# A change to a kernel

A Trainium2 kernel in Tile. Each change is traced through the code before it is run; then its result is given, and at the end why.

## The inputs

From the reference program:

~~~python
D_MODEL = 2048
BATCH = 1
SEQ = 256
DEPTH = 2
N_MIXERS = 3
PLE_DIM = 256
FFN_DIM = ((8 * D_MODEL + 3 * 256 - 1) // (3 * 256)) * 256
RMS_EPS = 1e-6
ROPE_THETA = 500000.0
NEG_INF = -1e30
FORCED_SCORE = 1e9
SSD_INNER = 2 * D_MODEL
SSD_HEAD_DIM = 64
SSD_HEADS = SSD_INNER // SSD_HEAD_DIM
SSD_GROUPS = 8
SSD_STATE = 128
SSD_CONV = 4
SSD_CHUNK = 128
SSD_CONV_DIM = SSD_INNER + 2 * SSD_GROUPS * SSD_STATE
SSD_PROJ = SSD_INNER + SSD_CONV_DIM + SSD_HEADS
LRU_WIDTH = D_MODEL
LRU_BLOCK_DIM = 256
LRU_BLOCKS = LRU_WIDTH // LRU_BLOCK_DIM
LRU_CONV = 4
LRU_C = 8.0
NSA_HEAD_DIM = 128
NSA_HEADS = D_MODEL // NSA_HEAD_DIM
NSA_KV_GROUPS = 4
NSA_HPG = NSA_HEADS // NSA_KV_GROUPS
NSA_QDIM = NSA_HEADS * NSA_HEAD_DIM
NSA_KVDIM = NSA_KV_GROUPS * NSA_HEAD_DIM
NSA_PROJ = NSA_QDIM + 6 * NSA_KVDIM + 3 * NSA_HEADS
ROT_DIM = NSA_HEAD_DIM // 4
CMP_LEN = 32
CMP_STRIDE = 16
SEL_LEN = 64
SEL_TOPK = 16
WINDOW = 512
Q_BLOCK = 128
N_NSA = DEPTH // N_MIXERS
~~~

The reference program's inputs, by name, type and shape:

~~~text
x: float32 [1, 256, 2048]
p: float32 [2, 1, 256, 256]
positions: int32 [1, 256]
norm_mix: float32 [2, 2048]
norm_ffn: float32 [2, 2048]
norm_ple: float32 [2, 2048]
w_ple_up: float32 [2, 256, 2048]
w_ple_gate: float32 [2, 2048, 2048]
w_ffn_in: float32 [2, 2048, 11264]
w_ffn_out: float32 [2, 5632, 2048]
norm_final: float32 [2048]
ssd_in_proj: float32 [1, 2048, 10304]
ssd_conv_w: float32 [1, 4, 6144]
ssd_conv_b: float32 [1, 6144]
ssd_dt_bias: float32 [1, 64]
ssd_a_log: float32 [1, 64]
ssd_d: float32 [1, 64]
ssd_norm: float32 [1, 4096]
ssd_out_proj: float32 [1, 4096, 2048]
lru_in_proj: float32 [1, 2048, 4096]
lru_conv_w: float32 [1, 4, 2048]
lru_conv_b: float32 [1, 2048]
lru_wa: float32 [1, 8, 256, 256]
lru_ba: float32 [1, 2048]
lru_wx: float32 [1, 8, 256, 256]
lru_bx: float32 [1, 2048]
lru_a_param: float32 [1, 2048]
lru_out_proj: float32 [1, 2048, 2048]
nsa_in_proj: float32 [0, 2048, 5168]
nsa_cmp_pe: float32 [0, 2, 32, 128]
nsa_cmp_w1: float32 [0, 2, 4096, 128]
nsa_cmp_w2: float32 [0, 2, 128, 128]
nsa_out_proj: float32 [0, 2048, 2048]
~~~

## The kernel

This version passes the check below.

~~~python
from collections import deque
from contextlib import ExitStack
import numpy as np
import concourse.bass as bass
import concourse.tile as tile
from concourse import mybir
from concourse._compat import with_exitstack
from concourse.masks import make_identity
F32 = mybir.dt.float32
F32R = mybir.dt.float32r
I32 = mybir.dt.int32
AF = mybir.ActivationFunctionType
ALU = mybir.AluOpType
P = 128
T = 256
D = 2048
KT = D // P
FFN = 5632
EPS = 1e-6
PW = 512
NB = PW // P
KG = 2
NCOPY = 30
COPY = 64 * 256 + 576
RUN = 16
_VEC = {}
_n = 0
for _name, _w in (
    ("norm_mix", 32), ("norm_ffn", 32), ("norm_ple", 32), ("norm_final", 16),
    ("ssd_cw", 4 * 48), ("ssd_cb", 48), ("ssd_norm", 32), ("ssd_d", 32),
    ("lru_cw", 64), ("lru_cb", 16), ("lru_ba", 16), ("lru_bx", 16), ("lru_ap", 16),
    ("dt_bias", 1), ("a_log", 1),
):
    _VEC[_name] = _n
    _n += _w
NVEC = _n
class Trunk:
    def __init__(self, ctx, tc):
        self.tc, self.nc = tc, tc.nc
        nc = self.nc
        pool = lambda name, bufs, **kw: ctx.enter_context(tc.tile_pool(name=name, bufs=bufs, **kw))
        self.const = pool("const", 1)
        self.act = pool("act", 48)
        self.wraw = pool("wraw", 5)
        self.wsp = pool("wsp", 4)
        self.tmp = pool("tmp", 2)
        self.ssd = pool("ssd", 2)
        self.dram = pool("dram", 1, space=bass.MemoryType.DRAM)
        self.ps = pool("ps", 8, space=bass.MemoryType.PSUM)
        self.side = deque()
        self.credit = 0.0
        self.last_table = None
        self.post = deque()
        c = self.const
        self.ident = c.tile([P, P], F32, name="ident")
        make_identity(nc, self.ident)
        self.ones = c.tile([P, P], F32, name="ones")
        nc.vector.memset(self.ones, 1.0)
        self.warm = c.tile([P, 1], F32, name="warm")
        nc.scalar.activation(self.warm, self.ones[:, :1], AF.Identity)
        self.vecs = c.tile([P, NVEC], F32, name="vecs")
        self.h = c.tile([P, KT, T], F32, name="h")
    def vec(self, name, i=0):
        o = _VEC[name] + i
        return self.vecs[:, o:o + 1]
    def table(self, out, in_, func, **kw):
        i = self.nc.scalar.activation(out, in_, func, **kw).ins
        if self.last_table is not None:
            self.tc.add_manual_dep(
                i, self.last_table.name,
                mybir.DependencyInfo(mybir.DependencyClass.NoSync, mybir.DependencyReason.DATA),
                reason="table order")
        self.last_table = i
    def behind(self, i, other):
        self.tc.add_manual_dep(
            i.ins, other.ins.name,
            mybir.DependencyInfo(mybir.DependencyClass.NoSync, mybir.DependencyReason.DATA),
            reason="place in the queue")
    def move(self, out, in_):
        self.behind(self.nc.sync.dma_start(out, in_), self.last_load)
    def bank(self):
        return self.ps.tile([P, 512], F32, name="bank", tag="bank")
    @staticmethod
    def advance(queue):
        while queue:
            try:
                next(queue[0])
                return
            except StopIteration:
                queue.popleft()
    def pump(self, n):
        self.credit = min(self.credit + n, n + 1)
        while self.credit >= 1:
            self.credit -= 1
            self.advance(self.side)
    def drain_post(self):
        while self.post:
            self.advance(self.post)
    def drain_side(self):
        while self.side:
            self.advance(self.side)
    def split(self, src):
        nc = self.nc
        x = self.act.tile([P, 2 * T], F32R, name="x", tag="a")
        nc.scalar.copy(x[:, :T], src)
        nc.vector.tensor_tensor(x[:, T:], src, x[:, :T].bitcast(F32), ALU.subtract)
        return x
    def split_scaled(self, src, w):
        nc = self.nc
        x = self.act.tile([P, 2 * T], F32R, name="x", tag="a")
        nc.scalar.activation(x[:, :T], src, AF.Copy, scale=w)
        nc.vector.scalar_tensor_tensor(x[:, T:], src, w, x[:, :T].bitcast(F32), ALU.mult, ALU.subtract)
        return x
    def total(self, b, t=None):
        nc = self.nc
        s = self.tmp.tile([P, T], F32, name="s", tag="s", bufs=3)
        nc.scalar.copy(s, b[:, T:])
        if t is None:
            t = self.tmp.tile([P, T], F32, name="t", tag="t", bufs=7)
        nc.vector.tensor_tensor(t, b[:, :T], s, ALU.add)
        return t
    def totals(self, banks):
        return [self.total(b) for b in banks]
    def scaled(self, t, r):
        self.nc.vector.tensor_tensor(t, t, r, ALU.mult)
        return t
    def square_add(self, acc, src, first, after=None, adder=None):
        nc = self.nc
        q = acc if first else self.tmp.tile([P, T], F32, name="q", tag="q")
        i = nc.scalar.activation(q, src, AF.Square).ins
        if after is not None:
            self.tc.add_manual_dep(
                i, after.name,
                mybir.DependencyInfo(mybir.DependencyClass.NoSync, mybir.DependencyReason.DATA),
                reason="not before")
        if not first:
            (adder or nc.vector).tensor_tensor(acc, acc, q, ALU.add)
    def rstd(self, acc, n, out, wait=4, last=False):
        nc = self.nc
        yield
        yield
        b = self.bank()
        for i, a in enumerate(acc):
            for c in range(2):
                nc.tensor.matmul(b[:, c:c + 1], a[:, c * P:(c + 1) * P], self.ones[:, 0:1],
                                 start=c + i == 0, stop=i == len(acc) - 1, skip_group_check=True)
        st = lambda name, dt=F32: self.tmp.tile([P, 2], dt, name=name, tag=name)
        v, t, hv = st("rs_v"), st("rs_t"), st("rs_h")
        nc.vector.tensor_scalar(v, b[:, 0:2], 1.0 / n, EPS, ALU.mult, ALU.add)
        nc.vector.tensor_scalar(hv, v, -0.5, None, ALU.mult)
        y = st("rs_y", I32)
        cur = y.bitcast(F32)
        if last:
            self.table(t, v, AF.Sqrt)
            nc.vector.reciprocal(cur, t)
        else:
            g = st("rs_g", I32)
            nc.vector.tensor_scalar(g, v.bitcast(I32), 1, None, ALU.logical_shift_right)
            nc.vector.tensor_scalar(y, g, -1, 0x5F3759DF, ALU.mult, ALU.add)
        for i in range(1 if last else 3):
            nc.vector.tensor_tensor(t, cur, cur, ALU.mult)
            nc.vector.tensor_tensor(t, t, hv, ALU.mult)
            nxt = st(f"rs_y{i % 2}")
            nc.vector.scalar_tensor_tensor(nxt, t, 1.5, cur, ALU.add, ALU.mult)
            cur = nxt
        for _ in range(wait):
            yield
        b2 = self.bank()
        for c in range(2):
            nc.tensor.transpose(b2[:, c * P:(c + 1) * P], cur[:, c:c + 1].to_broadcast([P, P]), self.ident)
        if last:
            out.append(b2[:, :T])
        else:
            r = self.tmp.tile([P, T], F32, name="r", tag="r", bufs=3)
            nc.scalar.copy(r, b2[:, :T])
            out.append(r)
    def weights(self, w, width=PW, kt=KG, also=None, single=False):
        nc = self.nc
        raw = self.wraw.tile([P, kt, width], F32, name="raw", tag="raw")
        if also:
            also()
        if not single:
            self.last_load = nc.sync.dma_start(raw, w)
        n = 1 if single else max(1, 1024 // width)
        for k in range(0, kt, n):
            hi = self.wsp.tile([P, n, width], F32R, name="hi", tag="hi")
            lo = self.wsp.tile([P, n, width], F32R, name="lo", tag="lo")
            src = raw[:, k:k + n, :]
            if single:
                nc.sync.dma_start(src, w[:, k:k + 1, :])
            self.last_hi = nc.scalar.copy(hi, src).ins
            nc.vector.tensor_tensor(lo, src, hi.bitcast(F32), ALU.subtract)
            yield [(hi[:, i, :], lo[:, i, :]) for i in range(n)]
    def panel(self, w, xs, pump=1.4, kt=KG, nb=NB, pre=None, post=True, apart=False):
        nc = self.nc
        banks = [self.bank() for _ in range(nb)]
        nk = w.shape[0] * kt
        todo = []
        size = RUN // nb
        count = [0, 0]
        def product(j, k, part, lo):
            b, x, wt = banks[j], xs[k], part[lo][:, j * P:(j + 1) * P]
            if apart and j == nb - 1:
                for h in range(1 if lo else 2):
                    nc.tensor.matmul(b[:, :T], wt, x[:, h * T:(h + 1) * T], start=k + lo + h == 0,
                                     stop=lo == 1 and k == nk - 1, skip_group_check=True)
            elif lo:
                self.last_product = nc.tensor.matmul(b[:, T:], wt, x[:, :T], start=False, stop=k == nk - 1,
                                                     skip_group_check=True)
            else:
                self.last_product = nc.tensor.matmul(b, wt, x, start=k == 0, stop=False, skip_group_check=True)
            count[0] += 1 if lo else 2
            while count[0] >= 3 * nb * (count[1] + 1):
                count[1] += 1
                if post:
                    self.advance(self.post)
                self.pump(pump)
        def group(last):
            if last and apart:
                for j in range(nb):
                    for lo in (0, 1):
                        for k, part in todo:
                            product(j, k, part, lo)
            else:
                for k, part in todo:
                    for j in range(nb):
                        product(j, k, part, 0)
                order = [(j, k, part) for k, part in todo for j in range(nb)]
                if last:
                    order.sort(key=lambda o: o[0])
                for j, k, part in order:
                    product(j, k, part, 1)
            todo.clear()
        k = 0
        for g in range(w.shape[0]):
            for parts in self.weights(w[g], nb * P, kt, pre and (lambda: pre(g)), bool(pre) and g < 2):
                for part in parts:
                    todo.append((k, part))
                    k += 1
                    if k == nk or len(todo) == size and not (apart and k > nk - 2 * size):
                        group(k == nk)
        if post:
            self.drain_post()
        return banks
    def norm_block(self, i, norm, layer, square=True):
        hb = self.h[:, i, :]
        if i == 0:
            self.u = []
        if norm != "norm_final":
            self.u.append(self.split_scaled(hb, self.vec(norm, layer * KT + i)))
        if square:
            self.norm_square(i, norm == "norm_final" and i == KT - 1)
        if norm == "norm_final" and i < KT - 2:
            self.nc.scalar.activation(hb, hb, AF.Copy, scale=self.vec(norm, i))
    def norm_square(self, i, apart=False, after=None):
        if i == 0 or apart:
            self.acc = [] if i == 0 else self.acc
            self.acc.append(self.tmp.tile([P, T], F32, name="acc", tag="acc"))
        if apart:
            self.nc.vector.tensor_tensor(self.acc[-1], self.h[:, i, :], self.h[:, i, :], ALU.mult)
        else:
            self.square_add(self.acc[-1], self.h[:, i, :], i == 0, after)
    def norm_end(self, last=False):
        out, acc = [], self.acc
        yield from self.rstd(acc, D, out, last=last)
        self.r = out[0]
    def add_to_h(self, i, t):
        hb = self.h[:, i, :]
        self.nc.vector.tensor_tensor(hb, hb, t, ALU.add)
    def out_product(self, w, xs, norm, layer, pump=1.25, between=None, panels=range(D // PW)):
        for n in panels:
            if between:
                between(n)
            for j, t in enumerate(self.totals(self.panel(w[n], xs, pump))):
                self.add_to_h(n * NB + j, t)
                if norm:
                    self.norm_block(n * NB + j, norm, layer)
    def conv(self, t, cw, cb, ntap, i, out):
        nc = self.nc
        nc.scalar.activation(out, t, AF.Identity, bias=self.vec(cb, i), scale=self.vec(cw, 3 * ntap + i))
        for d in (1, 2, 3):
            nc.vector.scalar_tensor_tensor(out[:, d:], t[:, :T - d], self.vec(cw, (3 - d) * ntap + i),
                                           out[:, d:], ALU.mult, ALU.add)
    def softplus(self, v, n):
        nc = self.nc
        e, s, q, p = (self.act.tile([P, n], F32, name=f"sp{k}", tag="a") for k in range(4))
        nc.vector.tensor_scalar(s, v, -1.0, None, ALU.mult)
        nc.vector.tensor_tensor(s, s, v, ALU.min)
        self.table(e, s, AF.Exp)
        yield
        nc.vector.tensor_scalar(s, e, 2.0, None, ALU.add)
        nc.vector.reciprocal(s, s)
        yield
        nc.vector.tensor_tensor(s, s, e, ALU.mult)
        nc.vector.tensor_tensor(q, s, s, ALU.mult)
        nc.vector.tensor_scalar(p, q, 2.0 / 17.0, None, ALU.mult)
        yield
        for k in (15, 13, 11, 9, 7, 5, 3):
            nc.vector.scalar_tensor_tensor(p, p, 2.0 / k, q, ALU.add, ALU.mult)
            if k in (13, 9, 5):
                yield
        nc.vector.scalar_tensor_tensor(p, p, 2.0, s, ALU.add, ALU.mult)
        nc.vector.tensor_scalar(s, v, 0.0, None, ALU.max)
        nc.vector.tensor_tensor(p, p, s, ALU.add)
        yield p
    def ssd_mixer(self, w_dt, w_in, w_out, load):
        nc = self.nc
        u = self.u = []
        self.r = None
        pool = self.ssd
        bc = [self.act.tile([P, 2, T], F32, name=f"bc{i}", tag="a") for i in range(8)]
        y, done = {}, []
        sums = self.dram.tile([NCOPY, COPY], F32, name="sums")
        es = {}
        def spread(g, j):
            e = es[g, j // 2] = pool.tile([P, 3, 4, P], F32, name="e", tag="e", bufs=4)
            n = g * 8 + 2 * j
            src = sums[0, n * T:(n + 4) * T]
            self.move(e[:, :2].rearrange("p m h c -> p (m h c)"),
                      bass.AP(src.tensor, src.offset, [[COPY, 16], [2 * COPY, 8], [1, 4 * T]]))
            add = lambda m: self.ncs[:, m, n:n + 4].unsqueeze(2).to_broadcast([P, 4, P])
            nc.gpsimd.tensor_tensor(e[:, 2], e[:, 1], add(2), ALU.add)
            for m in range(2):
                nc.gpsimd.tensor_tensor(e[:, m], e[:, m], add(m), ALU.add)
                nc.gpsimd.affine_select(
                    out=e[:, m], in_=e[:, m], compare_op=ALU.is_ge, fill=-1e30,
                    base=0, pattern=[[0, 4], [1, P]], channel_multiplier=-1)
        def conv_silu(j, t, out):
            c = self.tmp.tile([P, T], F32, name="c", tag="c", bufs=3)
            self.conv(t, "ssd_cw", "ssd_cb", 48, j, c)
            self.table(out, c, AF.Silu)
        def bc_part(n, ts, first=None):
            if first is not None:
                self.acc = [self.tmp.tile([P, T], F32, name="acc", tag="acc") for _ in range(2)]
                for k in range(KT):
                    self.square_add(self.acc[k % 2], self.h[:, k, :], k < 2, first, nc.gpsimd if k % 2 else None)
                    if k % 4 == 3:
                        yield
                yield from self.norm_end()
            for j, t in enumerate(ts):
                i = n * NB + j
                conv_silu(32 + i, self.scaled(t, self.r), bc[i // 2][:, i % 2, :])
                yield
                yield
        def dt_part(t):
            while self.r is None:
                yield
            v = self.act.tile([P, P], F32, name="dt_v", tag="a")
            half = [(slice(c * 64, c * 64 + 64), slice(c * P, c * P + P)) for c in range(2)]
            for p, c in half:
                nc.vector.tensor_tensor(v[p], t[p, c], self.r[p, c], ALU.mult)
            nc.vector.tensor_scalar(v, v, self.vec("dt_bias"), None, ALU.add)
            for dt in self.softplus(v, P):
                yield
            a = pool.tile([P, 1], F32, name="a_neg", tag="a_neg", bufs=1)
            self.table(a, self.vec("a_log"), AF.Exp)
            nc.vector.tensor_scalar(a, a, -1.0, None, ALU.mult)
            adt = self.act.tile([P, P], F32, name="adt", tag="a")
            nc.vector.tensor_scalar(adt, dt, a, None, ALU.mult)
            yield
            cs = self.act.tile([P, 2, P], F32, name="cs", tag="a")
            nc.vector.tensor_tensor_scan(cs[:, 0, :], self.ones, adt, 0.0, ALU.mult, ALU.add)
            nc.vector.tensor_scalar(cs[:64, 1, :], cs[:64, 0, :], -1.0, cs[:64, 0, P - 1:], ALU.mult, ALU.add)
            for c in range(2):
                self.move(sums[0, :64 * T].rearrange("(q c h l) -> c q h l", q=16, c=2, h=4)[c],
                          cs[64 * c:64 * c + 64, 0, :])
            for _ in range(4):
                yield
            b = self.bank()
            nc.tensor.transpose(b[:, :P], dt, self.ident)
            nc.tensor.transpose(b[:, P:2 * P], cs[:, 0, :], self.ident)
            nc.tensor.transpose(b[:, 2 * P:2 * P + 64], cs[:64, 1, :], self.ident[:64, :64])
            dts = pool.tile([P, 2, 64], F32, name="dts", tag="dts", bufs=1)
            ncs = pool.tile([P, 3, 64], F32, name="ncs", tag="ncs", bufs=1)
            flat = lambda t: t.rearrange("p c h -> p (c h)")
            nc.vector.tensor_copy(flat(dts), b[:, :P])
            nc.vector.tensor_scalar(flat(ncs[:, :2, :]), b[:, P:2 * P], -1.0, None, ALU.mult)
            nc.vector.tensor_copy(ncs[:, 2, :], b[:, 2 * P:2 * P + 64])
            self.dts, self.ncs = dts, ncs
            rows = sums[:, :64 * T]
            for n in range(1, NCOPY, 8):
                for _ in range(3):
                    yield
                m = min(n + 8, NCOPY)
                self.move(rows[n:m].rearrange("n (a b) -> n a b", b=1024),
                          rows[0:1].rearrange("n (a b) -> n a b", b=1024).to_broadcast([m - n, 16, 1024]))
            for j in (0, 2):
                for _ in range(3):
                    yield
                spread(0, j)
            for _ in range(4):
                yield
            yield from decays(0)
        def decays(g):
            b = self.bank()
            bt, ct = bc[g // 2][:, g % 2, :], bc[4 + g // 2][:, g % 2, :]
            b3 = b[:, :384].rearrange("p (m c) -> p m c", m=3)
            nc.tensor.matmul(b3[:, 0:3:2, :], bt[:, :P], ct, start=True, stop=True, skip_group_check=True)
            nc.tensor.matmul(b3[:, 1, :], bt[:, P:], ct[:, P:], start=False, stop=True, skip_group_check=True)
            cm = pool.tile([P, 3, P], F32, name="cm", tag="cm")
            nc.scalar.copy(cm, b3)
            for n in range(4):
                e = es[g, n // 2][:, :, n % 2 * 2:n % 2 * 2 + 2, :]
                self.table(e, e, AF.Exp)
                nc.vector.tensor_tensor(e, e, cm.unsqueeze(2).to_broadcast([P, 3, 2, P]), ALU.mult)
                yield
        def group(g, ts):
            xs = [self.act.tile([P, 2, T], F32, name=f"xs{i}", tag="a") for i in range(2)]
            xs = [t[:, i, :] for t in xs for i in range(2)]
            xdt = []
            for j, t in enumerate(ts):
                conv_silu(g * NB + j, self.scaled(t, self.r), xs[j])
                if g < 7 and j % 2 == 0:
                    spread(g + 1, j)
                yield
            ahead = decays(g + 1) if g < 7 else iter(())
            def tokens(c):
                b = self.bank()
                for j in range(NB):
                    i = nc.tensor.transpose(b[:, j * P:(j + 1) * P], xs[j][:, c * P:(c + 1) * P], self.ident)
                    self.behind(i, self.last_product)
                x = self.act.tile([P, PW], F32, name="xdt", tag="a")
                nc.vector.tensor_tensor(
                    x.rearrange("p (h c) -> p h c", h=8), b.rearrange("p (h c) -> p h c", h=8),
                    self.dts[:, c, g * 8:g * 8 + 8].unsqueeze(2).to_broadcast([P, 8, 64]), ALU.mult)
                xdt.append(x)
            def outputs(j):
                yb = self.bank()
                for i in (j, j + 1):
                    for hh in range(2):
                        e = es[g, j // 2][:, :, (i - j) * 2 + hh, :]
                        ch = slice(i * P + hh * 64, i * P + hh * 64 + 64)
                        o = yb[hh * 64:hh * 64 + 64, (i - j) * T:(i - j + 1) * T]
                        nc.tensor.matmul(o, xdt[0][:, ch], e[:, 0:3:2, :], start=i == j, stop=False,
                                         skip_group_check=True)
                        nc.tensor.matmul(o[:, P:256], xdt[1][:, ch], e[:, 1, :], start=False, stop=True,
                                         skip_group_check=True)
                t = y[g, j // 2] = self.act.tile([P, 2, T], F32, name="y", tag="a")
                for i in (j, j + 1):
                    nc.vector.scalar_tensor_tensor(t[:, i - j, :], xs[i], self.vec("ssd_d", g * NB + i),
                                                   yb[:, (i - j) * T:(i - j + 1) * T], ALU.mult, ALU.add)
            for n in range(6):
                if n % 2:
                    next(ahead, None)
                yield
            tokens(0)
            yield
            next(ahead, None)
            yield
            tokens(1)
            yield
            next(ahead, None)
            yield
            yield
            outputs(0)
            outputs(2)
            for _ in ahead:
                yield
            done.append(g)
        def gated(g, ts):
            while len(done) <= g:
                self.advance(self.side)
            acc = self.tmp.tile([P, T], F32, name="gacc", tag="gacc", bufs=1)
            for j, t in enumerate(ts):
                self.scaled(t, self.r)
                z = self.tmp.tile([P, T], F32, name="c", tag="c", bufs=3)
                self.table(z, t, AF.Silu)
                yj = y[g, j // 2][:, j % 2, :]
                nc.vector.tensor_tensor(yj, yj, z, ALU.mult)
                self.square_add(acc, yj, j == 0)
                yield
            out = []
            yield from self.rstd([acc], 512, out)
            for j in range(NB):
                t = self.tmp.tile([P, T], F32, name="c", tag="c", bufs=3)
                nc.vector.scalar_tensor_tensor(t, y[g, j // 2][:, j % 2, :], self.vec("ssd_norm", g * NB + j),
                                               out[0], ALU.mult, ALU.mult)
                yn.append(self.split(t))
                yield
        ts = self.totals(self.panel(w_in[18], u, pre=load))
        self.post.append(bc_part(2, ts, self.last_hi))
        self.side.append(dt_part(self.totals(self.panel(w_dt, u, kt=8, nb=1, post=False))[0]))
        ts = self.totals(self.panel(w_in[19], u))
        self.post.append(bc_part(3, ts))
        for n in (0, 1):
            ts = self.totals(self.panel(w_in[16 + n], u, pump=0.6))
            self.post.append(bc_part(n, ts))
        for g in range(8):
            ts = self.totals(self.panel(w_in[8 + g], u, pump=1.35))
            self.side.append(group(g, ts))
        yn = []
        for g in range(8):
            ts = self.totals(self.panel(w_in[g], u))
            self.post.append(gated(g, ts))
        self.out_product(w_out, yn, "norm_ffn", 0)
    def lru_mixer(self, w_in, w_gates, w_out):
        nc, u = self.nc, self.u
        sp = self.softplus_neg_a()
        xc, xop = [], []
        def convs(n, ts):
            if n == 0:
                yield from self.norm_end()
            for j, t in enumerate(ts):
                self.scaled(t, self.r)
                i = n * NB + j
                if i % 2 == 0:
                    xc.append(self.act.tile([P, 2, T], F32, name="xc", tag="a"))
                c = xc[-1][:, i % 2, :]
                self.conv(t, "lru_cw", "lru_cb", 16, i, c)
                yield
                xop.append(self.split(c))
                yield
            self.side.append(gates(n))
        hs = []
        def gates(q):
            quad = lambda name: [t[:, i, :] for t in [
                self.act.tile([P, 2, T], F32, name=f"{name}{k}", tag="a") for k in range(2)] for i in range(2)]
            rt, it = quad("rt"), quad("it")
            for m, (bias, dst) in enumerate((("lru_ba", rt), ("lru_bx", it))):
                ws = [t for ts in self.weights(w_gates[q, m], T, 4) for t in ts]
                for blk in range(2):
                    for j in range(2):
                        b = self.bank()
                        for k in range(2):
                            hi, lo = ws[blk * 2 + k]
                            x = xop[q * 4 + blk * 2 + k]
                            nc.tensor.matmul(b, hi[:, j * P:(j + 1) * P], x,
                                             start=k == 0, stop=False, skip_group_check=True)
                            nc.tensor.matmul(b[:, T:], lo[:, j * P:(j + 1) * P], x[:, :T],
                                             start=False, stop=k == 1, skip_group_check=True)
                        t = self.total(b)
                        self.table(dst[blk * 2 + j], t, AF.Sigmoid,
                                             bias=self.vec(bias, q * 4 + blk * 2 + j))
                        yield
            th, at = quad("th"), quad("at")
            for j in range(4):
                i = q * 4 + j
                self.table(th[j], rt[j], AF.Tanh, scale=sp[1][:, i:i + 1])
            yield
            for j in range(4):
                i = q * 4 + j
                self.table(at[j], rt[j], AF.Exp, scale=sp[0][:, i:i + 1])
            yield
            for j in range(4):
                i = q * 4 + j
                a = at[j]
                e2 = self.tmp.tile([P, T], F32, name="c", tag="c", bufs=3)
                nc.vector.tensor_tensor(e2, a, a, ALU.mult)
                nc.vector.scalar_tensor_tensor(th[j], e2, 1.0, th[j], ALU.add, ALU.mult)
                nc.vector.tensor_tensor(it[j], it[j], xc[i // 2][:, i % 2, :], ALU.mult)
                yield
            for j in range(4):
                self.table(th[j], th[j], AF.Sqrt, scale=2.0 ** 60)
            yield
            for j in range(4):
                bt = th[j]
                nc.vector.scalar_tensor_tensor(bt, bt, 2.0 ** -30, it[j], ALU.mult, ALU.mult)
                if j % 2 == 0:
                    hs.append(self.act.tile([P, 2, T], F32, name="hs", tag="a"))
                nc.vector.tensor_tensor_scan(hs[-1][:, j % 2, :], at[j], bt, 0.0, ALU.mult, ALU.add)
                yield
        ys = [], []
        def gated(n, gt):
            for t in gt:
                self.table(t, self.scaled(t, self.r), AF.Gelu_apprx_tanh)
            yield
            for j, t in enumerate(gt):
                i = n * NB + j
                nc.vector.tensor_tensor(t, t, hs[i // 2][:, i % 2, :], ALU.mult)
                ys[n // 2].append(self.split(t))
                yield
        for kind, n in (("x", 0), ("x", 1), ("g", 0), ("x", 2), ("g", 1), ("x", 3), ("o", 0), ("o", 1),
                        ("g", 2), ("g", 3), ("o", 2), ("o", 3), ("o", 4), ("o", 5), ("o", 6), ("o", 7)):
            if kind == "x":
                self.post.append(convs(n, self.totals(self.panel(w_in[4 + n], u, pump=1.15))))
            elif kind == "g":
                gt = [self.act.tile([P, 2, T], F32, name=f"gt{i}", tag="a") for i in range(2)]
                gt = [t[:, i, :] for t in gt for i in range(2)]
                for b, t in zip(self.panel(w_in[n], u, pump=1.15), gt):
                    self.total(b, t)
                self.side.append(gated(n, gt))
            else:
                m = n // 4
                while len(ys[m]) < 8:
                    self.advance(self.side)
                self.out_product(w_out[:, 4 * m:4 * m + 4], ys[m], "norm_ffn" if m else None, 1,
                                 pump=0.8, panels=(n % 4,))
    def softplus_neg_a(self):
        nc, pool = self.nc, self.const
        v = pool.tile([P, KT], F32, name="ap_v")
        o = _VEC["lru_ap"]
        nc.vector.tensor_scalar(v, self.vecs[:, o:o + KT], -1.0, None, ALU.mult)
        *_, p = self.softplus(v, KT)
        neg = pool.tile([P, KT], F32, name="ap_neg")
        pos = pool.tile([P, KT], F32, name="ap_pos")
        nc.vector.tensor_scalar(neg, p, -8.0, None, ALU.mult)
        nc.vector.tensor_scalar(pos, p, 8.0, None, ALU.mult)
        return neg, pos
    def ffn(self, layer, w_in, w_out, between):
        nc, u = self.nc, self.u
        def gate(ts, gs, first):
            if first:
                yield from self.norm_end()
            for t in ts:
                s = self.tmp.tile([P, T], F32, name="sg", tag="sg", bufs=4)
                self.table(s, self.scaled(t, self.r), AF.Silu)
                nc.vector.tensor_tensor(s, s, self.r, ALU.mult)
                gs.append(s)
                yield
        def hidden(ts, gs, hid):
            for t, s in zip(ts, gs):
                nc.vector.tensor_tensor(t, t, s, ALU.mult)
                hid.append(self.split(t))
                yield
        for g0, g1 in ((0, 6), (6, 11)):
            hid = []
            for n in range(g0, g1):
                gs = []
                self.post.append(gate(self.totals(self.panel(w_in[2 * n], u)), gs, n == 0))
                self.post.append(hidden(self.totals(self.panel(w_in[2 * n + 1], u)), gs, hid))
            last = g1 == 11
            self.out_product(w_out[:, 2 * g0:2 * g1], hid, "norm_ple" if last else None, layer,
                             between=between if last else None)
    def ple_up(self, n, w_up, pt, up):
        for j, b in enumerate(self.panel(w_up[n], pt, kt=2)):
            if j % 2 == 0:
                up.append(self.act.tile([P, 2, T], F32, name="up", tag="a"))
            self.total(b, up[-1][:, j % 2, :])
    def ple(self, w_gate, up, norm, nlayer):
        nc, u = self.nc, self.u
        def gate(n, ts, last):
            if n == 0:
                yield from self.norm_end()
            for j, t in enumerate(ts):
                i = n * NB + j
                if t is None:
                    t = self.tmp.tile([P, T], F32, name="t", tag="t", bufs=7)
                    nc.vector.tensor_tensor(t, banks[j][:, :T], self.r, ALU.mult)
                else:
                    self.scaled(t, self.r)
                self.table(t, t, AF.Sigmoid)
                if last and j == NB - 1:
                    self.table(self.warm, self.ones[:, :1], AF.Sqrt)
                nc.vector.tensor_tensor(t, t, up[i // 2][:, i % 2, :], ALU.mult)
                self.add_to_h(i, t)
                self.norm_block(i, norm, nlayer)
                if last and j == NB - 1:
                    for k in (i - 1, i):
                        self.nc.scalar.activation(self.h[:, k, :], self.h[:, k, :], AF.Copy,
                                                  scale=self.vec(norm, k))
                yield
                yield
                yield
        for n in range(D // PW):
            last = norm == "norm_final" and n == D // PW - 1
            banks = self.panel(w_gate[n], u, apart=last)
            ts = self.totals(banks[:NB - last]) + [None] * last
            self.post.append(gate(n, ts, last))
        self.drain_post()
@with_exitstack
def trunk(ctx, tc, xT, pT, vecs, w_dt, w_ssd_in, w_ssd_out, w_lru_in, w_lru_gates, w_lru_out,
          w_ffn_in, w_ffn_out, w_ple_up, w_ple_gate, out):
    nc = tc.nc
    k = Trunk(ctx, tc)
    def load(g):
        for i in (g * 2, g * 2 + 1) if g == 0 else ():
            nc.sync.dma_start(k.h[:, i, :], xT[:, i, :])
            if i == 0:
                nc.sync.dma_start(k.vecs[:, :32], vecs[:, :32])
        if g:
            nc.sync.dma_start(k.h[:, g * 2:g * 2 + 2, :], xT[:, g * 2:g * 2 + 2, :])
        if g == 7:
            nc.sync.dma_start(k.vecs[:, 32:], vecs[:, 32:])
        for i in range(g * 2, g * 2 + 2):
            k.u.append(k.split_scaled(k.h[:, i, :], k.vec("norm_mix", i)))
    for layer in range(2):
        if layer == 0:
            k.ssd_mixer(w_dt, w_ssd_in, w_ssd_out, load)
        else:
            k.lru_mixer(w_lru_in, w_lru_gates, w_lru_out)
        up, ops = [], []
        def between(n):
            if n == 0:
                pt = k.act.tile([P, 2, T], F32, name="pt", tag="a")
                nc.sync.dma_start(pt, pT[:, layer])
                ops.extend(k.split(pt[:, i, :]) for i in range(2))
            elif n == 1:
                k.ple_up(0, w_ple_up[layer], ops, up)
                k.ple_up(1, w_ple_up[layer], ops, up)
            elif n == 2:
                k.ple_up(2, w_ple_up[layer], ops, up)
                k.ple_up(3, w_ple_up[layer], ops, up)
        k.ffn(layer, w_ffn_in[layer], w_ffn_out[layer], between)
        k.ple(w_ple_gate[layer], up, "norm_final" if layer else "norm_mix", 1 - layer)
    for _ in k.norm_end(True):
        pass
    i = 0
    for n in (1, 2, 3, 4, 4, 2):
        o = k.h[:, i:i + n, :]
        nc.vector.tensor_tensor(o, o, k.r.unsqueeze(1).to_broadcast([P, n, T]), ALU.mult)
        nc.sync.dma_start(out[:, i:i + n, :], o)
        i += n
def _tiles(w, kg=KG, pw=PW):
    k, n = w.shape
    return np.ascontiguousarray(w.reshape(k // (P * kg), kg, P, n // pw, pw).transpose(3, 0, 2, 1, 4))
def _cols(v):
    return v.reshape(-1, P).T
def _layout(a):
    f = {}
    x = a["x"][0]
    f["xT"] = x.reshape(T, KT, P).transpose(2, 1, 0)
    f["pT"] = a["p"][:, 0].reshape(2, T, 2, P).transpose(3, 0, 2, 1)
    heads = lambda v: np.concatenate([v, v]).reshape(P, 1)
    vec = {
        "norm_mix": _cols(a["norm_mix"]), "norm_ffn": _cols(a["norm_ffn"]), "norm_ple": _cols(a["norm_ple"]),
        "norm_final": _cols(a["norm_final"]), "ssd_cw": _cols(a["ssd_conv_w"][0]),
        "ssd_cb": _cols(a["ssd_conv_b"][0]), "ssd_norm": _cols(a["ssd_norm"][0]),
        "ssd_d": _cols(np.repeat(a["ssd_d"][0], 64)), "lru_cw": _cols(a["lru_conv_w"][0]),
        "lru_cb": _cols(a["lru_conv_b"][0]), "lru_ba": _cols(a["lru_ba"][0]), "lru_bx": _cols(a["lru_bx"][0]),
        "lru_ap": _cols(a["lru_a_param"][0]), "dt_bias": heads(a["ssd_dt_bias"][0]),
        "a_log": heads(a["ssd_a_log"][0]),
    }
    f["vecs"] = np.concatenate([vec[n] for n in _VEC], axis=1)
    w = a["ssd_in_proj"][0]
    dt = w[:, 10240:]
    f["w_dt"] = np.concatenate([dt, dt], axis=1).reshape(2, 8, P, P).transpose(0, 2, 1, 3)
    f["w_ssd_in"] = _tiles(w[:, :10240])
    f["w_ssd_out"] = _tiles(a["ssd_out_proj"][0])
    f["w_lru_in"] = _tiles(a["lru_in_proj"][0])
    g = np.stack([a["lru_wa"][0], a["lru_wx"][0]])
    f["w_lru_gates"] = g.reshape(2, 4, 4, P, T).transpose(1, 0, 3, 2, 4)
    f["w_lru_out"] = _tiles(a["lru_out_proj"][0])
    fi = a["w_ffn_in"].reshape(2, D, 2, 11, PW).transpose(0, 1, 3, 2, 4).reshape(2, D, 2 * FFN)
    f["w_ffn_in"] = np.stack([_tiles(fi[i]) for i in range(2)])
    f["w_ffn_out"] = np.stack([_tiles(a["w_ffn_out"][i]) for i in range(2)])
    f["w_ple_up"] = np.stack([_tiles(a["w_ple_up"][i], 2) for i in range(2)])
    f["w_ple_gate"] = np.stack([_tiles(a["w_ple_gate"][i]) for i in range(2)])
    return {n: np.ascontiguousarray(v) for n, v in f.items()}
def kernel(**inputs):
    import concourse.bacc as bacc
    from concourse.bass_utils import run_bass_kernel_spmd
    nc = bacc.Bacc("TRN2", target_bir_lowering=False, num_devices=1, dynamic_dma_scratch_size=1024)
    arrays, args = {}, {}
    for name, v in _layout({n: np.asarray(v) for n, v in inputs.items()}).items():
        arrays[f"in_{name}_dram"] = v
        args[name] = nc.dram_tensor(f"in_{name}_dram", v.shape, mybir.dt.from_np(v.dtype),
                                    kind="ExternalInput").ap()
    out = nc.dram_tensor("out_0_dram", (P, KT, T), F32, kind="ExternalOutput").ap()
    with tile.TileContext(nc) as tc:
        trunk(tc, out=out, **args)
    r = run_bass_kernel_spmd(nc, [arrays], core_ids=[0])
    y = r.results[0]["out_0_dram"]
    return np.ascontiguousarray(y.transpose(2, 1, 0).reshape(1, T, D))
~~~

## The check

Each version is built for the chip and then run in the instruction-level simulator with its race detector on. The run must end, and the outputs must be finite and agree with the reference within bounds. A version can fail by a data race, a semaphore race, a deadlock, NaN or inf, wrong values, a read of memory that it has not written, or a refusal by the build. The simulator fills memory that was never written with NaN and refuses most reads of bytes that still belong to an earlier tile. Tile gives a tile its slot at its first write; tiles of one tag take their slots in the order in which the code first writes them, while other ready work may be reordered; a deadlock over slots is found when the kernel is built.

## Change 1, to the kernel above

~~~diff
--- before.py
+++ after.py
@@ -325,6 +325,17 @@
                 nc.gpsimd.affine_select(
                     out=e[:, m], in_=e[:, m], compare_op=ALU.is_ge, fill=-1e30,
                     base=0, pattern=[[0, 4], [1, P]], channel_multiplier=-1)
+        def rates():
+            raw = self.wraw.tile([P, KT, 64], F32, name="raw", tag="raw")
+            nc.sync.dma_start(raw, w_dt)
+            w = self.act.tile([P, KT, 64], F32, name="w_dt", tag="w_dt", bufs=1)
+            nc.vector.tensor_tensor(w, raw, self.vecs[:, :KT].unsqueeze(2).to_broadcast([P, KT, 64]), ALU.mult)
+            b = self.bank()
+            for k in range(KT):
+                for c in range(2):
+                    nc.tensor.matmul(b[c * 64:c * 64 + 64, :P], w[:, k, :], self.h[:, k, c * P:(c + 1) * P],
+                                     start=k == 0, stop=k == KT - 1, skip_group_check=True)
+            return b
         def conv_silu(j, t, out):
             c = self.tmp.tile([P, T], F32, name="c", tag="c", bufs=3)
             self.conv(t, "ssd_cw", "ssd_cb", 48, j, c)
@@ -342,13 +353,13 @@
                 conv_silu(32 + i, self.scaled(t, self.r), bc[i // 2][:, i % 2, :])
                 yield
                 yield
-        def dt_part(t):
+        def dt_part(b):
             while self.r is None:
                 yield
             v = self.act.tile([P, P], F32, name="dt_v", tag="a")
             half = [(slice(c * 64, c * 64 + 64), slice(c * P, c * P + P)) for c in range(2)]
             for p, c in half:
-                nc.vector.tensor_tensor(v[p], t[p, c], self.r[p, c], ALU.mult)
+                nc.vector.tensor_tensor(v[p], b[p, :P], self.r[p, c], ALU.mult)
             nc.vector.tensor_scalar(v, v, self.vec("dt_bias"), None, ALU.add)
             for dt in self.softplus(v, P):
                 yield
@@ -479,7 +490,7 @@
                 yield
         ts = self.totals(self.panel(w_in[18], u, pre=load))
         self.post.append(bc_part(2, ts, self.last_hi))
-        self.side.append(dt_part(self.totals(self.panel(w_dt, u, kt=8, nb=1, post=False))[0]))
+        self.side.append(dt_part(rates()))
         ts = self.totals(self.panel(w_in[19], u))
         self.post.append(bc_part(3, ts))
         for n in (0, 1):
@@ -723,7 +734,7 @@
     f["vecs"] = np.concatenate([vec[n] for n in _VEC], axis=1)
     w = a["ssd_in_proj"][0]
     dt = w[:, 10240:]
-    f["w_dt"] = np.concatenate([dt, dt], axis=1).reshape(2, 8, P, P).transpose(0, 2, 1, 3)
+    f["w_dt"] = dt.reshape(KT, P, 64).transpose(1, 0, 2)
     f["w_ssd_in"] = _tiles(w[:, :10240])
     f["w_ssd_out"] = _tiles(a["ssd_out_proj"][0])
     f["w_lru_in"] = _tiles(a["lru_in_proj"][0])
~~~

### Trace

1. The diff, hunk by hunk.
 - `rates()` is added: a `raw` tile [P, 16, 64] F32 in pool `wraw` (tag "raw"), one DMA from `w_dt`, a new tile `w` in pool `act` under a new tag "w_dt" with `bufs=1`, a VectorE multiply by `vecs[:, :16]`, one PSUM bank, and 32 matmuls from F32 operands.
 - `dt_part(t)` becomes `dt_part(b)`, and its first multiply reads `b[p, :P]` (PSUM) instead of `t[p, c]` (SBUF).
 - The call becomes `dt_part(rates())`; the one-bank panel over `w_dt` with its `totals` goes.
 - `_layout` gives `w_dt` the shape (128, 16, 64).

2. Host layout. `dt` is [2048, 64], since SSD_PROJ = 4096 + 6144 + 64 = 10304 and 10304 − 10240 = 64. `reshape(16, 128, 64).transpose(1, 0, 2)` gives element [p, k, n] = dt[k*128 + p, n]. The raw tile has the same shape, and h[p, k, t] is x[t, k*128 + p]. Contraction over p and k is therefore right, and the DMA shapes match.

3. Scaling. The old operand was `split_scaled(h, vec("norm_mix", i))`. Here `self.vecs[:, :KT]` holds columns 0 to 15, which are norm_mix of layer 0. They are written by `nc.sync.dma_start(k.vecs[:, :32], vecs[:, :32])` in `load(0)`, before `rates()` is traced. The broadcast [P,16] → [P,16,64] fits `raw`. All sixteen blocks of h are loaded by `load(0..7)` during the panel over `w_in[18]`. Nothing adds to h before the first `out_product`, so h is still the raw input. This closes.

4. Matmul. For k=0, c=0: stationary w[:,0,:] is [128, 64], moving is h[:,0,0:128], output is b[0:64, :128]. For c=1 the output is b[64:128, :128]. Does the second `start=True` clear the first group's bits? The Trainium skill's PSUM page gives the zero region as the bank times the 32-partition quadrants written. Here these are quadrants 0–1 against 2–3, so the two groups are independent. At k=7 both accumulate and at k=15 both stop. The two halves are column tiles 0 and 64 with the full 128 rows, not different row tiles, so they raise no row-tile collision. Both operands are F32, so their dtypes agree. This closes.

5. The read in `dt_part`. `nc.vector.tensor_tensor(v[p], b[p, :P], self.r[p, c], ALU.mult)` has one PSUM input and one SBUF input. For c=1 these are b[64:128, 0:128] and r[64:128, 128:256], and both start at partition 64. Only one tensor input is in PSUM, and every column read was written by the matmuls. The value is the dt projection of token c*128 + col, as before.

6. Bank count. b stays live until `self.r` exists. `self.r` comes from `norm_end` in the post queue during the panel over `w_in[19]`: four panel banks, b, and at most the two of `rstd` make seven of eight. The panel's banks are first written before `rstd`'s, and neither waits on b's release. No slot cycle appears.

7. Removed block. The panel with `post=False` did no post advance, but its default pump could advance `side`, which was empty then. It set `last_load` and `last_product`. `last_product` is next used in `tokens`, after later panels set it again. `last_load` is next used in the `move` calls of `dt_part`; the panel over `w_in[18]` set it for g ≥ 2 and later panels set it again. `last_hi` is passed to `bc_part` before the removed call. This closes.

8. SBUF space. The new tag adds 16*64*4 = 4096 bytes per partition. The raw tile is also 4096 bytes, equal to the existing 2*512*4, so that tag does not grow. Is there room for 4096 more? The sum in bytes per partition, small tiles rounded up to 32:
 - const: ident 512, ones 512, warm 32, vecs 546*4 = 2184 → 2208, h 16*256*4 = 16384, the three `ap_*` tiles 3*64 = 192. Sum 19840.
 - act, tag "a": 48 * 2048 = 98304.
 - wraw: 5 * 4096 = 20480.
 - wsp: hi and lo, each 4 * 4096. Sum 32768.
 - tmp: s 3, t 7, q 2, acc 2, gacc 1, r 3, c 3, sg 4, that is 25 of 1024 = 25600; seven `rs_*` tags of two slots at 32 = 448. Sum 26048.
 - ssd: e 4*(3*4*128*4 = 6144) = 24576, a_neg 32, dts 512, ncs 768, cm 2*1536 = 3072. Sum 28960.
 Running total: 19840 + 98304 = 118144; + 20480 = 138624; + 32768 = 171392; + 26048 = 197440; + 28960 = 226400.

9. Against the limit. The Trainium skill's SBUF page gives 224 KiB active per partition, 229376 bytes. The kernel sets `dynamic_dma_scratch_size=1024`; taken out, 228352 remain. The passing code fits at 226400, with 1952 spare (2976 without the scratch). With the new tag the total is 230496, which exceeds even the bare 229376 by 1120.

10. Does any saving offset it? NVEC re-added: 112 + 192 + 48 + 32 + 32 + 64 + 64 + 2 = 546. Without the 32-byte rounding the total falls by 24 + 28 + 28 + 14*24 = 416 to 230080, still 704 over. The removed panel used only tags "raw", "hi", "lo", "s" and "t", and all of them keep their sizes: `hi` is still 2*512*4 from the other panels, and `t` still has `bufs=7`. All the SBUF pools are entered on the one `ctx` and live together through the kernel, so "w_dt" with its own slot cannot reuse another tag's bytes. The overflow stands.

11. Weighing. The projection's arithmetic, accumulation bits, operand placement and bank pressure all close. The SBUF total does not: 4096 bytes were added where at most 2976 were free. That is certain on every schedule and met while the kernel is built, before any instruction runs. The forecast is a refusal by the build for lack of SBUF space.

Verdict before the run: the build refuses it (chance of passing: 4 in 100).

### Result

The version was refused by the build.

~~~text
ValueError: Not enough space for pool "ssd" with 28.28125 kb per partition, max_allocated=0 in MemoryType.SB. There was 26.03125 kb per partition left
  Pool allocated at kernel.py:41
  line 761, in kernel: trunk(tc, out=out, **args)
~~~

## Trying a fix

Steps 8 to 10 found this fault. The message's 28.28125 kb is step 8's 28960 for pool "ssd"; 26.03125 kb remains, 2304 bytes too few. The tag "w_dt" takes 4096, so scaling `raw` in place cures it.

~~~diff
--- before.py
+++ after.py
@@ -329,10 +329,9 @@
             raw = self.wraw.tile([P, KT, 64], F32, name="raw", tag="raw")
             nc.sync.dma_start(raw, w_dt)
-            w = self.act.tile([P, KT, 64], F32, name="w_dt", tag="w_dt", bufs=1)
-            nc.vector.tensor_tensor(w, raw, self.vecs[:, :KT].unsqueeze(2).to_broadcast([P, KT, 64]), ALU.mult)
+            nc.vector.tensor_tensor(raw, raw, self.vecs[:, :KT].unsqueeze(2).to_broadcast([P, KT, 64]), ALU.mult)
             b = self.bank()
             for k in range(KT):
                 for c in range(2):
-                    nc.tensor.matmul(b[c * 64:c * 64 + 64, :P], w[:, k, :], self.h[:, k, c * P:(c + 1) * P],
+                    nc.tensor.matmul(b[c * 64:c * 64 + 64, :P], raw[:, k, :], self.h[:, k, c * P:(c + 1) * P],
                                      start=k == 0, stop=k == KT - 1, skip_group_check=True)
             return b
~~~

The pools lose 4096 bytes against a shortfall of 2304, so "ssd" fits with 1792 to spare. The multiply reads and writes the same elements, and Tile orders the matmuls after it. One of five `raw` slots is now held until the 32 matmuls end; they need only h, vecs and a bank, so no slot cycle arises. The remaining risk is a fault in the projection that the refusal hid; `outputs` already writes two partition halves of a bank this way. Chance of passing: 91 in 100.

The patched version passed the check.

The run confirms that the kernel builds with `raw` scaled in place and that its values, races and bank use pass the check; it was not run on a chip. The patch cures the fault. It gives up the separate operand tile: a slot of `wraw` stays taken until the 32 matmuls have read it, where the multiply alone would have released it, so there is less room for weight loads ahead. No other place needs mending.

## Why change 1 failed

In SBUF, without `offset=`, each tag of a pool reserves its own slots beside those of every other tag, for as long as the pool is open. The rule comes from how Tile's pools work. The pool named in a refusal is the one for which too little space was left, which need not be the one that grew. Before the change the projection used only tags that other panels use too, so it added nothing to the total.

On a chip. The build refuses this version, so no program exists and nothing reaches a chip.

The trace in hindsight. The forecast was right, and steps 8 to 10 decided it.

Step 9 is false in "with 1952 spare". The message leaves 26656 bytes for "ssd"; adding back 4096 and subtracting 28960 gives 1792, so the figure is 160 too high. Whether the 160 belong to the sum of the earlier pools or to the limit is not shown.

The refusal did not test steps 2 to 7. The host layout, the `dt_part` read and the two halves of one bank stand unchanged in the patched version, which passed.

To carry over. When a change adds a tile under a new tag to a kernel whose SBUF is nearly full, add up every pool in bytes per partition; a tile that is reused in place, or that takes an existing tag and is no larger than its slots, adds nothing to the total, though it may have to wait for a slot.
